# A change to a kernel

A Trainium2 kernel in raw Bass. Each change is traced through the code before it is run; then its result is given, and at the end why.

## The inputs

From the reference program:

~~~python
D_MODEL = 1024
BATCH = 1
SEQ = 1024
DEPTH = 2
DEC_BATCH = 8
DEC_SEQ = 8
PAST_LEN = 512
PAGE_SIZE = 128
N_MIXERS = 2
N_GDN = (DEPTH + 1) // 2
N_NSA = DEPTH // 2
GDN_HEADS = 8
GDN_DK = 128
GDN_DV = 128
GDN_CONV = 4
GDN_CHUNK = 64
GDN_QKV = GDN_HEADS * (2 * GDN_DK + GDN_DV)
GDN_IN = GDN_QKV + GDN_HEADS * GDN_DV + 2 * GDN_HEADS
NSA_HEADS = 16
NSA_KV_GROUPS = 2
NSA_HPG = NSA_HEADS // NSA_KV_GROUPS
NSA_DH = 64
NSA_KV_DIM = NSA_KV_GROUPS * NSA_DH
CMP_LEN = 32
CMP_STRIDE = 16
CMP_HID = 256
SEL_BLOCK = 64
SEL_TOP = 16
WINDOW = 512
Q_BLOCK = 128
NSA_IN = NSA_HEADS * NSA_DH + 6 * NSA_KV_DIM + 3 * NSA_HEADS
D_FF = ((-(-8 * D_MODEL // 3) + 255) // 256) * 256
RMS_EPS = 1e-6
L2_EPS = 1e-6
NEG_BIG = -1e30
kernel_name = 'hybrid_gdn_nsa_decoder_step'
~~~

The reference program's inputs, by name, type and shape:

~~~text
x_prompt: float32 [1, 1024, 1024]
x_sample: float32 [8, 8, 1024]
cache_nsa_kv: float32 [1, 40, 128, 4, 2, 64]
cache_nsa_win: float32 [1, 8, 512, 2, 2, 64]
state_gdn: float32 [1, 8, 8, 128, 128]
state_gdn_conv: float32 [1, 8, 3, 3072]
page_table: int32 [8, 4]
norm1_w: float32 [2, 1024]
norm2_w: float32 [2, 1024]
final_norm_w: float32 [1024]
gdn_w_in: float32 [1, 1024, 4112]
gdn_conv_w: float32 [1, 4, 3072]
gdn_A_log: float32 [1, 8]
gdn_dt_bias: float32 [1, 8]
gdn_norm_w: float32 [1, 128]
gdn_w_out: float32 [1, 1024, 1024]
nsa_w_in: float32 [1, 1024, 1840]
nsa_pe_k: float32 [1, 32, 64]
nsa_pe_v: float32 [1, 32, 64]
nsa_cmp_w1_k: float32 [1, 2048, 256]
nsa_cmp_w2_k: float32 [1, 256, 64]
nsa_cmp_w1_v: float32 [1, 2048, 256]
nsa_cmp_w2_v: float32 [1, 256, 64]
nsa_w_out: float32 [1, 1024, 1024]
ffn_w_in: float32 [2, 1024, 5632]
ffn_w_out: float32 [2, 2816, 1024]
~~~

## The kernel

This version passes the check below. Parts that the changes do not touch are left out, as marked.

~~~python
from contextlib import ExitStack
import numpy as np
import concourse.bass as bass
from concourse import mybir
F32 = mybir.dt.float32
I32 = mybir.dt.int32
ALU = mybir.AluOpType
ACT = mybir.ActivationFunctionType
AX = mybir.AxisListType
ds = bass.ds
P = 128
D = 1024
KD = D // P
TP = 1024
NB, TS = 8, 8
NS = NB * TS
NT = TP + NS
HG = 8
# ... lines 19 to 21 left out
DFF = 2816
KF = DFF // P
NH = 16
DH = 64
NPG = 4
NPHYS = 40
NCMP = 63
# ... lines 29 to 31 left out
CH = [(0, 363), (363, 363), (726, 362)]
CONST = {}
def const_table():
    cols = []
    def add(name, a):
# ... lines 37 to 66 left out
    add("s_new_add", np.where(k8 <= t, 0, NEG))
    add("s_far_add", np.where(k8 >= t, 0, NEG))
    add("eps", np.full((P, 1), EPS))
    add("eps_dk", np.full((P, 1), EPS * P))
    add("one", np.ones((P, 1)))
    return np.concatenate(cols, 1)
const_table()
NCONST = sum(w for _, w in CONST.values())
class Core:
    pass
def open_core(nc, ctx, io):
    c = Core()
# ... lines 79 to 84 stand in the diff
    c.xT = sb("xT", KD * NT)[:, :].rearrange("p (k t) -> p k t", k=KD)
    c.xn = sb("xn", KD * NT)[:, :].rearrange("p (k t) -> p k t", k=KD)
    c.xTf = c.xT.rearrange("p k t -> p (k t)")
    c.xnf = c.xn.rearrange("p k t -> p (k t)")
    c.normw = sb("normw", P)[:, :]
    c.convw = sb("convw", 96)[:, :]
    c.W = 32900
    c.work = sb("work", c.W)
    c.tail = c.W - 24 * 24 - 24 * 27 - 54 * HG
# ... lines 94 to 99 left out
    c.at = 0
    return c
def const(c, name):
    o, w = CONST[name]
    return c.ct[:, o:o + w]
def take(c, cols):
    a = c.work[:, c.at:c.at + cols]
    c.at += cols
    assert c.at <= c.W, c.at
    return a
def bank(c, b, n=1):
    return c.ps[:, 512 * b:512 * (b + n)]
def proj_acc(c, first):
    return [bank(c, first + b)[:, 0:n] for b, (_, n) in enumerate(CH)]
def proj_psum(c, slot):
    o = 1536 * slot
    return [c.ps[:, o + 512 * b:o + 512 * b + n] for b, (_, n) in enumerate(CH)]
def proj_parts(c, first):
    o = 512 * first
    two = c.ps[:, o:o + 1024].rearrange("p (b n) -> p b n", b=2)[:, :, 0:CH[1][1]]
    return [(0, CH[2][0], two), (CH[2][0], CH[2][1], c.ps[:, o + 1024:o + 1024 + CH[2][1]])]
def like(a, acc):
    return a if len(acc.shape) == 2 else a.rearrange("p (b n) -> p b n", b=2)
def sems(nc, ctx, c, *names):
    c.n += 1
    new = [nc.alloc_semaphore(f"{n}_{c.n}") for n in names]
    c.open_sems += new
# ... lines 127 to 135 stand in the diff
    rows = take(c, 9 * D).rearrange("p (t d) -> p t d", t=9)
    cv = take(c, QKV)
    vec = take(c, 4 * P)
    with ExitStack() as ctx:
        ld, ldc, tr, ev, zero, cpy = sems(nc, ctx, c, "loaded", "consts_loaded", "turned", "evacuated", "zeroed", "zero2")
        with nc.Block() as block:
            @block.sync
            def _(sp):
                sp.dma_start(c.ct[:, :], io["consts"]).then_inc(ldc, 16)
                sp.dma_start(rows[:, 0:8, :], io["x_prompt"][0].rearrange("(t p) d -> p t d", p=P)).then_inc(ld, 16)
                sp.dma_start(rows[0:NS, 8, :], io["x_sample"].rearrange("b t d -> (b t) d")).then_inc(ld, 16)
# ... lines 147 to 155 left out
            def _(pool):
                pool.memset(vec[:, :], 0.0).then_inc(zero, 1)
# ... lines 158 to 162 left out
            def _(pe):
                pe.wait_ge(ldc, 16)
                pe.wait_ge(ld, 9 * 16)
                for n, (src, dst) in enumerate(jobs):
                    if n >= 8:
                        pe.wait_ge(ev, n - 7)
                    r = src.shape[0]
                    pe.transpose(bank(c, n % 8)[:, 0:r], src, const(c, "ident")[0:r, 0:r]).then_inc(tr, 1)
            @block.vector
            def _(dve):
                for n, (src, dst) in enumerate(jobs):
                    dve.wait_ge(tr, n + 1)
                    w = dst.shape[1]
                    dve.tensor_copy(dst, bank(c, n % 8)[:, 0:w]).then_inc(ev, 1)
def norm_stage(c, which, out, base):
    nc = c.nc
    c.at = base
    sq = take(c, 2 * NT).rearrange("p (s t) -> p s t", s=2)
    rt = take(c, NT)
    with ExitStack() as ctx:
        sqr, ss, root, inv, done = sems(nc, ctx, c, "squared", "summed", "rooted", "inverted", "normed")
        acc = proj_psum(c, 0)
        with nc.Block() as block:
            @block.scalar
            def _(act):
                for k in range(KD):
                    if k >= 2:
                        act.wait_ge(ss, k - 1)
                    act.activation(sq[:, k % 2, :], c.xT[:, k, :], ACT.Square).then_inc(sqr, 1)
                act.wait_ge(ss, KD)
                for (o, w), a in zip(CH, acc):
                    act.activation(rt[:, o:o + w], a, ACT.Sqrt, bias=const(c, "eps"), scale=1.0 / D).then_inc(root, 1)
            @block.tensor
            def _(pe):
                for k in range(KD):
                    pe.wait_ge(sqr, k + 1)
                    for n, ((o, w), a) in enumerate(zip(CH, acc)):
                        mm = pe.matmul(a, const(c, "ones"), sq[:, k % 2, o:o + w], start=(k == 0), stop=(k == KD - 1))
                    mm.then_inc(ss, 1)
            @block.vector
            def _(dve):
                dve.wait_ge(root, 3)
                dve.reciprocal(rt[:, :], rt[:, :]).then_inc(inv, 1)
                dve.wait_ge(inv, 1)
                for k in range(KD):
                    dve.scalar_tensor_tensor(out=out[:, k, :], in0=c.xT[:, k, :], scalar=c.normw[:, which * 8 + k:which * 8 + k + 1],
                                             in1=rt[:, :], op0=ALU.mult, op1=ALU.mult).then_inc(done, 1)
def mm_tile(pe, dst, w, rhs, nk):
    for (o, n), a in zip(CH, dst):
# ... lines 212 to 280 stand in the diff
                        o = (i + 1) * (2 * P) + j * P
                        sp.dma_start(wb[2 * j], w_in[:, :, ds(o, P)]).then_inc(gw[j], 16)
# ... lines 283 to 299 stand in the diff
                        act.wait_ge(prod, i * 4 + 2 * j + 1)
                        for o, n, acc in proj_parts(c, 0):
                            act.activation(like(sg[:, o:o + n], acc), acc, ACT.Silu).then_inc(silu, 1)
# ... lines 303 to 308 stand in the diff
                        dve.wait_ge(silu, i * 4 + 2 * j + 3)
# ... lines 310 to 318 stand in the diff
    nc, io = c.nc, c.io
    c.at = 0
    wba = take(c, KD * 16).rearrange("p (k f) -> p k f", k=KD)
    row = take(c, 16)
    ba = take(c, 144)
    t1, t2, t3 = take(c, 72), take(c, 72), take(c, 72)
    rb = take(c, 16)
    gs, tot = take(c, 72), take(c, 72)
    par = c.par.rearrange("p (h q c) -> p q c h", h=HG, q=6)
# ... lines 328 to 330 left out
    with ExitStack() as ctx:
        ld, z, pm, step, a1, pg = sems(nc, ctx, c, "gate_inputs", "zeroed", "products", "vector_step", "scalar_step", "sums")
        with nc.Block() as block:
            @block.sync
            def _(sp):
                sp.dma_start(wba, io["gdn_w_in"][0].rearrange("(k p) f -> p k f", p=P)[:, :, 4096:4112]).then_inc(ld, 16)
                sp.dma_start(row[0:1, 0:8], io["gdn_dt_bias"]).then_inc(ld, 16)
                sp.dma_start(row[0:1, 8:16], io["gdn_A_log"]).then_inc(ld, 16)
            @block.gpsimd
            def _(pool):
                pool.memset(ba, 0.0).then_inc(z, 1)
                pool.memset(gs, 0.0).then_inc(z, 1)
                pool.memset(tot, 0.0).then_inc(z, 1)
# ... lines 344 to 359 left out
            def _(act):
                act.wait_ge(step, 4)
                act.activation(par[:, BETA], ba3[:, :, 0:8], ACT.Sigmoid).then_inc(a1, 1)
                act.activation(rb[:, 8:16], rb[:, 8:16], ACT.Exp).then_inc(a1, 1)
                act.activation(t2, t2, ACT.Exp, scale=-1.0).then_inc(a1, 1)
                act.wait_ge(a1, 3)
                act.activation(t2, t2, ACT.Ln, bias=const(c, "one")).then_inc(a1, 1)
                act.wait_ge(step, 11)
                act.activation(par[:, TAIL], v(gs), ACT.Exp).then_inc(a1, 1)
                act.activation(par[:, ETOT], v(tot), ACT.Exp).then_inc(a1, 1)
# ... lines 370 to 422 left out
    return next(FILL[k] for k in (step, step[:2], step[0], None) if k in FILL)
def step_of(count):
    done = 0
# ... lines 426 to 430 left out
def gdn_stage(c):
    nc, io = c.nc, c.io
    c.at = 0
    w = [take(c, KD * P).rearrange("p (k f) -> p k f", k=KD) for _ in range(4)]
    yT = take(c, HG * NT)
    qT, kT, vT, zT = [take(c, NT) for _ in range(4)]
    nxt = [take(c, NT) for _ in range(4)]
    cin = take(c, 3 + TP + NB * (3 + TS))
    sq = take(c, NT)
# ... lines 440 to 448 left out
    st = [st0, st1]
    w_in = io["gdn_w_in"][0].rearrange("(k p) f -> p k f", p=P)
# ... lines 451 to 472 left out
    class Turn:
        def __init__(self, parts, more):
            self.left = sorted(parts, key=lambda e: e[0]) if more else []
        def before(self, *step):
            while self.left and step_of(self.left[0][0]) <= STEPS.index(step):
                self.left.pop(0)[1]()
    with ExitStack() as ctx:
        names = ["parked", "states_loaded", "states_stored", "state_out"] + [f"w{j}_loaded" for j in range(4)]
        (parked, s0l, sns, sto, *wl) = sems(nc, ctx, c, *names)
        (pj, hist, raw, conv, sil, sqd, ssd, rooted, nconv, kq, vz, lnd) = sems(
            nc, ctx, c, "tile_projected", "history_set", "tile_copied", "conv_done", "activated",
            "squared", "summed", "root_ready", "conv_rows_kept", "key_query_ready", "gate_ready", "log_taken")
# ... lines 485 to 492 left out
        with nc.Block() as block:
# ... lines 494 to 800 left out
            def _(dve):
# ... lines 802 to 805 left out
                def conv_tap(n, j, t, settle, first=False):
# ... lines 807 to 818 left out
                    ins = dve.scalar_tensor_tensor(out=ys, in0=sview(cin, t, TS), scalar=tap, in1=ys, op0=ALU.mult, op1=ALU.add)
# ... lines 820 to 823 left out
                def normed(n, j):
                    dve.wait_ge(rooted, n * 2 + 2)
                    dve.tensor_tensor((qT, kT)[j], nxt[j], rq[j], ALU.mult).then_inc(kq, 1)
                def head(i, more):
# ... lines 828 to 840 left out
                    for gi, g in enumerate(GROUPS):
# ... lines 842 to 846 left out
                        for k in range(g["n"]):
                            gc = par(GCUM, g["c0"] + k, g["r"])
                            dve.tensor_scalar(blk(e1, g, k), ps(C, g, k), gc, 0.0, ALU.subtract, ALU.max)
                            ins = dve.tensor_scalar(blk(e2, g, k), ps(C, g, k), gc, 0.0, ALU.subtract, ALU.min)
# ... lines 851 to 913 left out
                    for b in range(NB):
                        ins = dve.scalar_tensor_tensor(out=sn[:, b * P:(b + 1) * P], in0=s0[:, b * P:(b + 1) * P], scalar=eb[:, b:b + 1],
# ... lines 916 to 941 left out
            def _(pool):
# ... lines 943 to 955 left out
                def head(i, more):
                    turn = Turn([(T_END[j], lambda j=j: conv_edges(i + 1, j, False)) for j in range(3)], more)
                    for gi, g in enumerate(GROUPS):
                        turn.before("p3", gi)
                        pool.wait_ge(v3, i * 3 + gi + 1)
                        for l, s in enumerate(g["lv"]):
# ... lines 962 to 964 left out
                            pool.tensor_tensor(grp(ml, g), grp(lt, g), mask(f"mt{s}", g), ALU.mult).then_inc(mlr, 1)
                        if gi == 1:
                            for k in range(NC):
                                if k:
                                    turn.before("kS", k)
                                turn.before("u", k)
                                turn.before("dS", k)
                    turn.before("kss")
                for j in range(3):
                    conv_edges(0, j, True)
                with pool.Fori(0, HG - 1) as i:
                    head(i, True)
# ... lines 977 to 993 stand in the diff
                    if n >= 8:
                        pe.wait_ge(ev, n - 7)
                    pe.transpose(bank(c, n % 8)[0:27, 0:P], c.newconv[:, n * 27:(n + 1) * 27], const(c, "ident")).then_inc(tr, 1)
            @block.vector
            def _(dve):
# ... lines 999 to 1029 stand in the diff
                    sp.wait_ge(ev, 8 * t + 8)
                    if t < 8:
                        sp.dma_start(io["out0"][0, t * P:(t + 1) * P, :], rows[:, t, :]).then_inc(st_, 16)
                    else:
                        sp.dma_start(io["out1"].rearrange("b t d -> (b t) d"), rows[0:NS, t, :]).then_inc(st_, 16)
                sp.wait_ge(st_, 9 * 16)
class Nsa:
    pass
def nsa_buffers(c):
    c.at = 0
    a = Nsa()
    a.qTf = take(c, HG * NT)
    a.qT = a.qTf.rearrange("p (k t) -> p k t", k=HG)
    a.kvT = take(c, 6 * NT).rearrange("p (k t) -> p k t", k=6)
    a.rows = take(c, 9 * 6 * P).rearrange("p (t f) -> p t f", t=9)
    a.gates = take(c, 9 * 48).rearrange("p (t f) -> p t f", t=9)
    a.kc = take(c, 320)
    a.vcp = take(c, P)
    a.vcs = take(c, NB * P)
    a.vnew = take(c, NB * 2 * P)
# ... lines 1050 to 1081 stand in the diff
                sp.dma_start(park, a.gates[0:NS, 8, :]).then_inc(gst, 16)
                sp.wait_ge(gst, 16)
                for gh in range(NH):
                    sp.dma_start(a.sgates[gh * TS:(gh + 1) * TS, :].rearrange("t (b r) -> t b r", b=NB),
                                 park[:, gh * 3:gh * 3 + 3].rearrange("(b t) r -> t b r", b=NB)).then_inc(vn, 16)
                sp.wait_ge(ev, len(jobs))
                for b in range(NB):
                    for n, k in enumerate((3, 5)):
                        o = (b * 2 + n) * P
                        sp.dma_start(a.vnew[0:TS, o:o + P], a.rows[b * TS:(b + 1) * TS, 8, k * P:(k + 1) * P]).then_inc(vn, 16)
                sp.dma_start(io["out2"][0, 0].rearrange("(t p) k g d -> p t (k g d)", p=P), a.rows[:, 0:8, 0:512]).then_inc(st, 16)
                sp.dma_start(io["out3"][0].rearrange("b t k g d -> (b t) (k g d)"), a.rows[0:NS, 8, 0:512]).then_inc(st, 16)
                sp.dma_start(io["out4"][0, 0].rearrange("(t p) k g d -> p t (k g d)", p=P), a.rows[:, 4:8, 512:768]).then_inc(st, 16)
                for b in range(NB):
                    sp.dma_start(io["out5"][0, b].rearrange("r k g d -> r (k g d)")[PAST - TS:PAST],
                                 a.rows[b * TS:(b + 1) * TS, 8, 512:768]).then_inc(st, 16)
                sp.wait_ge(st, 16 * (4 + NB))
                sp.wait_ge(vn, 16 * (NH + 2 * NB))
            @block.tensor
            def _(pe):
                pe.wait_ge(wl, 16)
# ... lines 1103 to 1114 left out
            def _(act):
                act.wait_ge(gm, 1)
                act.activation(a.gates[:, 0:8, :], bank(c, 0)[:, 0:384].rearrange("p (t f) -> p t f", t=8), ACT.Sigmoid).then_inc(gd, 1)
                act.activation(a.gates[0:NS, 8, :], bank(c, 0)[0:NS, 384:432], ACT.Sigmoid).then_inc(gd, 1)
            @block.vector
            def _(dve):
                for n, (t, k) in enumerate(jobs):
                    dve.wait_ge(tr, n + 1)
                    r = P if t < 8 else NS
                    dve.tensor_copy(a.rows[0:r, t, k * P:(k + 1) * P], bank(c, 1 + n % 7)[0:r, 0:P]).then_inc(ev, 1)
def compress_stage(c, a):
    nc, io = c.nc, c.io
    c.at = a.free
    NPAIR = TP // 2 + NB * PAST // 2
    NW = NPAIR // 8
    LJ = 16
    xp = take(c, 2 * (NPAIR + LJ)).rearrange("p (g n) -> p g n", g=2)
    hid = take(c, 4 * NW).rearrange("p (n m) -> p n m", n=4)
    w2 = take(c, 4 * DH).rearrange("p (k n f) -> p k n f", k=2, n=2)
    bias = take(c, 4)
    SLOTS = NB * NPG // 2
    ring = c.xnf[:, 0:SLOTS * 256].rearrange("p (s q f) -> p s q f", s=SLOTS, q=2)
    w1 = c.xnf[:, 4096:8192].rearrange("p (j f) -> p j f", j=LJ)
    pos = c.xnf[0:LJ, 8192:8192 + 2 * P].rearrange("p (k f) -> p k f", k=2)
    pool_d = io["cache_nsa_kv"][0].rearrange("n (t q) k f d -> n k t q (f d)", q=2)
    PIECES, JOBS = 4, 11
    LP = LJ // PIECES
    with ExitStack() as ctx:
        wl = sems(nc, ctx, c, *[f"w1_piece{q}_loaded" for q in range(PIECES)])
        pgl = sems(nc, ctx, c, *[f"pages{q}_loaded" for q in range(4)])
        w2l, pel, tr, kept, pm, bc, hd, om, od = sems(
            nc, ctx, c, "w2_loaded", "positions_loaded", "turned", "pairs_kept", "piece_multiplied", "bias_copied",
            "hidden_done", "out_product", "out_copied")
        with nc.Block() as block:
# ... lines 1149 to 1160 left out
            def _(pool):
                for kind in range(2):
                    for q in range(4):
                        if kind:
                            pool.wait_ge(tr, 5 + 2 * q)
                        with pool.Fori(0, 4) as i:
                            for hf in range(2):
                                page = pool.value_load(c.pages[0:1, ds(i * 2 + (q * 8 + hf), 1)], min_val=0, max_val=NPHYS - 1)
                                dst = c.xnf[hf * 64:hf * 64 + 64, ds(i * 256 + q * 1024, 256)].rearrange("p (q f) -> p q f", q=2)
# ... lines 1170 to 1227 left out
            def _(dve):
# ... lines 1229 to 1242 left out
                def keep_bias(kind):
# ... lines 1244 to 1246 left out
                    for n in range(4):
                        ins = dve.tensor_copy(bias[:, n:n + 1], bank(c, n)[:, NW:NW + 1])
# ... lines 1249 to 1261 left out
            def _(act):
                for kind in range(2):
                    act.wait_ge(bc, kind + 1)
                    if kind:
                        act.wait_ge(om, 1)
                    for n in range(4):
                        ins = act.activation(hid[:, n, :], bank(c, n)[:, 0:NW], ACT.Silu, bias=bias[:, n:n + 1])
                    ins.then_inc(hd, 1)
def prompt_attention(c, a):
    nc = c.nc
    c.at = a.free
# ... lines 1273 to 1283 left out
        w0 = max(0, i - 4)
# ... lines 1285 to 1298 left out
    S, W = 0, 1024
    with ExitStack() as ctx:
        qc, sc, mx, ex, tr, kept, okept, pv, cb, dc, mc = sems(
            nc, ctx, c, "queries_copied", "scores_done", "maxima_ready", "probs_ready", "group_turned", "group_kept", "output_kept",
            "unit_multiplied", "combined", "vector_chain", "masked")
        with nc.Block() as block:
# ... lines 1305 to 1397 left out
            def _(dve):
# ... lines 1399 to 1423 left out
                with dve.Fori(0, HG) as t:
# ... lines 1425 to 1429 left out
                    def coefficients(u):
# ... lines 1431 to 1436 left out
                        if u == 0 or u == 1:
                            settle(ins)
                            ins = dve.tensor_tensor(coef[:, o:o + 1], coef[:, o:o + 1], const(c, "row_has_cmp"), ALU.mult)
                        settle(ins)
                    def combine(u):
# ... lines 1442 to 1445 left out
                        acc = [c.ps[:, 3072 + 512 * (u % 2) + br * P + g * DH:3072 + 512 * (u % 2) + br * P + (g + 1) * DH] for br in range(3)]
# ... lines 1447 to 1470 left out
def sample_attention(c, a):
    nc, io = c.nc, c.io
    c.at = a.free
# ... lines 1474 to 1491 left out
    with ExitStack() as ctx:
        kl0, kl1, wnl, kt_, ktc, qc, sc, scp, mx, ex, cf, tr, ev, pv, cb, ot, od, vc, used = sems(
# ... lines 1494 to 1497 left out
        with nc.Block() as block:
            @block.gpsimd
            def _(pool):
                pool.sem_inc(pv, 1)
                with pool.Fori(0, NB // 2) as i:
                    for j in range(2):
                        pool.wait_ge(pv, i * 2 + 1)
                        for n in range(NPG):
                            page = pool.value_load(c.pages[0:1, ds(i * 8 + j * 4 + n, 1)], min_val=0, max_val=NPHYS - 1)
                            pool.dma_start(kv[j][:, n, :], pool_d[ds(page, 1), :, 256:512].rearrange("o p f -> p (o f)")).then_inc(kl[j], 16)
            @block.sync
            def _(sp):
                sp.dma_start(wn, win_d[0]).then_inc(wnl, 16)
                with sp.Fori(0, NB - 1) as b:
                    sp.wait_ge(pv, b + 2)
                    sp.dma_start(wn, win_d[ds(b + 1, 1)].rearrange("o p n f -> p (o n) f")).then_inc(wnl, 16)
# ... lines 1514 to 1530 left out
            def _(pe):
                with pe.Fori(0, NB // 2) as i:
                    for j in range(2):
# ... lines 1534 to 1544 left out
                        for g in range(2):
                            rows = slice(g * DH, (g + 1) * DH)
# ... lines 1547 to 1567 left out
            def _(dve):
                CHAIN = 6
                with dve.Fori(0, NB) as b:
# ... lines 1571 to 1589 left out
                    for br, (o, n) in enumerate(RANGE):
                        ins = dve.tensor_reduce(nmax[:, br:br + 1], sb[:, o:o + n], AX.X, ALU.max, negate=True)
# ... lines 1592 to 1595 left out
                    for x in range(3):
                        dve.wait_ge(tr, b * 3 + x + 1)
                        ws = [w for *_, w in GR[x]]
                        lo = 0
                        while lo < len(ws):
# ... lines 1601 to 1603 left out
                            ins = dve.tensor_copy(pts[x % 2][0:ws[lo], lo * P:hi * P], bank(c, 5 + x % 2)[0:ws[lo], lo * P:hi * P])
                            lo = hi
                        ins.then_inc(ev, 1)
                    dve.wait_ge(pv, b + 2)
                    acc = bank(c, 7)
                    settle(dve.tensor_scalar(ob[:, 0:DH], acc[:, 0:DH], coef[:, 0:1], None, ALU.mult))
                    for br in (1, 2):
                        settle(dve.scalar_tensor_tensor(out=ob[:, 0:DH], in0=acc[:, br * DH:(br + 1) * DH], scalar=coef[:, br:br + 1],
                                                        in1=ob[:, 0:DH], op0=ALU.mult, op1=ALU.add))
                    dve.tensor_copy(ob[:, DH:P], ob[:, 0:DH]).then_inc(cb, 1)
                    dve.wait_ge(ot, b + 1)
                    xo = c.xn[:, :, ds(b * TS + TP, TS)]
                    dve.tensor_copy(xo[0:DH], bank(c, 0)[0:DH, 0:NS].rearrange("p (h t) -> p h t", h=HG))
                    dve.tensor_copy(xo[DH:P], bank(c, 0)[DH:P, NS:P].rearrange("p (h t) -> p h t", h=HG)).then_inc(od, 1)
                    assert n_chain[0] == CHAIN, n_chain
            @block.scalar
            def _(act):
                with act.Fori(0, NB) as b:
                    act.wait_ge(mx, b + 1)
# ... lines 1623 to 1655 stand in the diff
        'ffn_w_in', 'ffn_w_out']
_OUTS = [(1, 1024, 1024), (8, 8, 1024), (1, 1, 1024, 4, 2, 64), (1, 8, 8, 4, 2, 64), (1, 1, 512, 2, 2, 64),
         (1, 8, 512, 2, 2, 64), (1, 1, 8, 128, 128), (1, 8, 8, 128, 128), (1, 1, 3, 3072), (1, 8, 3, 3072)]
def kernel(**inputs):
    import concourse.bacc as _bacc
    from concourse.bass_utils import run_bass_kernel_spmd as _run
    nc = _bacc.Bacc("TRN2", target_bir_lowering=False, num_devices=1)
    arrays, io = {}, {}
    for name in _INS:
        a = np.ascontiguousarray(inputs[name])
        arrays[f"in_{name}_dram"] = a
        io[name] = nc.dram_tensor(f"in_{name}_dram", a.shape, mybir.dt.from_np(a.dtype), kind="ExternalInput").ap()
    table = const_table()
    arrays["in_consts_dram"] = table
    io["consts"] = nc.dram_tensor("in_consts_dram", table.shape, F32, kind="ExternalInput").ap()
    for i, shape in enumerate(_OUTS):
        io[f"out{i}"] = nc.dram_tensor(f"out_{i}_dram", shape, F32, kind="ExternalOutput").ap()
# ... lines 1673 to 1675 left out
~~~

## The check

Each version is built for the chip and then run in the instruction-level simulator with its race detector on. The run must end, and the outputs must be finite and agree with the reference within bounds. A version can fail by a data race, a semaphore race, a deadlock, NaN or inf, wrong values, a read of memory that it has not written, or a refusal by the build. The simulator fills memory that was never written with NaN and refuses most reads of bytes that still belong to an earlier tile.

## Change 1, to the kernel above

~~~diff
--- before.py
+++ after.py
@@ -79,6 +79,7 @@
     c.nc, c.io = nc, io
     c.n = 0
     c.open_sems = []
+    c.in_flight = []
     def sb(name, cols):
         return ctx.enter_context(nc.sbuf_tensor(name, [P, cols], F32))
     c.ct = sb("consts", NCONST)
@@ -127,9 +128,9 @@
     return new
 def recycle_semaphores(c):
     c.nc.all_engine_barrier()
-    c.nc.clear_and_free_semaphores(c.open_sems)
+    c.nc.clear_and_free_semaphores([s for s in c.open_sems if s not in c.in_flight])
     c.nc.all_engine_barrier()
-    c.open_sems = []
+    c.open_sems = list(c.in_flight)
 def load_stage(c):
     nc, io = c.nc, c.io
     c.at = 0
@@ -212,69 +213,160 @@
         for k in range(nk):
             mm = pe.matmul(a, w[:, k, :], rhs[:, k, o:o + n], start=(k == 0), stop=(k == nk - 1))
     return mm
-def proj_stage(c, nk, tiles, src, rhs, wbuf, evac):
+class Norm:
+    def __init__(self, which, ssq, sq):
+        self.which, self.ssq, self.sq = which, ssq, sq
+def normalise(c, dve, p, j, inv, n, done):
+    o, w = CH[j]
+    dve.reciprocal(p.sq[:, o:o + w], p.sq[:, o:o + w]).then_inc(inv, 1)
+    dve.wait_ge(inv, n)
+    for k in range(KD):
+        dve.scalar_tensor_tensor(out=c.xn[:, k, o:o + w], in0=c.xT[:, k, o:o + w], scalar=c.normw[:, p.which * 8 + k:p.which * 8 + k + 1],
+                                 in1=p.sq[:, o:o + w], op0=ALU.mult, op1=ALU.mult).then_inc(done, 1)
+def square_sum(c, pe, p, j, b):
+    o, w = CH[j]
+    pe.matmul(bank(c, b)[:, 0:w], const(c, "ones"), p.ssq[:, o:o + w], start=True, stop=False)
+    return pe.matmul(bank(c, b)[:, 0:w], const(c, "ones"), p.sq[:, o:o + w], start=False, stop=True)
+def root_of(c, act, p, j, b):
+    o, w = CH[j]
+    return act.activation(p.sq[:, o:o + w], bank(c, b)[:, 0:w], ACT.Sqrt, bias=const(c, "eps"), scale=1.0 / D)
+def mm_first(c, pe, p, dst, w, normed, summed):
+    for j, ((o, n), a) in enumerate(zip(CH, dst)):
+        if j == 1:
+            square_sum(c, pe, p, 2, 6).then_inc(summed, 1)
+        for k in range(KD):
+            if j:
+                pe.wait_ge(normed, KD * (j - 1) + k + 1)
+            mm = pe.matmul(a, w[:, k, :], c.xn[:, k, o:o + n], start=(k == 0), stop=(k == KD - 1))
+    return mm
+def out_stage(c, nk, src, rhs, wbuf, wl, issued, p, after=None, back=None):
     nc = c.nc
+    npc = len(src(0, 0))
+    half = KD // 2 - 1
     with ExitStack() as ctx:
-        w0, w1, mm0, mm1, free0, free1 = sems(
-            nc, ctx, c, "w0_loaded", "w1_loaded", "tile0_done", "tile1_done", "tile0_taken", "tile1_taken")
-        wl, mmd, free = (w0, w1), (mm0, mm1), (free0, free1)
-        npc = len(src(0, 0))
+        mm0, mm1, free0, free1, last, upd, sqd, added, summed, root, inv, done = sems(
+            nc, ctx, c, "tile0_done", "tile1_done", "tile0_taken", "tile1_taken", "last_tile_chunk", "last_rows_updated", "rows_squared",
+            "squares_added", "squares_summed", "rooted", "inverted", "normed")
+        mmd, free = (mm0, mm1), (free0, free1)
         with nc.Block() as block:
             @block.sync
             def _(sp):
-                for j in range(2):
+                for j in range(issued, 2):
                     for dst, s in src(j, j):
                         sp.dma_start(dst, s).then_inc(wl[j], 16)
-                with sp.Fori(0, tiles // 2 - 1) as i:
+                with sp.Fori(0, half) as i:
                     for j in range(2):
                         sp.wait_ge(mmd[j], i + 1)
                         for dst, s in src(2 * i + 2 + j, j):
                             sp.dma_start(dst, s).then_inc(wl[j], 16)
+                if after:
+                    after(sp, mmd[0])
             @block.tensor
             def _(pe):
-                with pe.Fori(0, tiles // 2) as i:
+                def tile(i, j):
+                    pe.wait_ge(wl[j], (i + 1) * (16 * npc))
+                    pe.wait_ge(free[j], i * 2 + 1)
+                    mm_tile(pe, proj_psum(c, j), wbuf[j], rhs, nk).then_inc(mmd[j], 1)
+                with pe.Fori(0, half) as i:
                     for j in range(2):
-                        pe.wait_ge(wl[j], (i + 1) * (16 * npc))
-                        pe.wait_ge(free[j], i * 2 + 1)
-                        mm_tile(pe, proj_psum(c, j), wbuf[j], rhs, nk).then_inc(mmd[j], 1)
+                        tile(i, j)
+                tile(half, 0)
+                pe.wait_ge(wl[1], (half + 1) * (16 * npc))
+                pe.wait_ge(free[1], half * 2 + 1)
+                for j, ((o, n), a) in enumerate(zip(CH, proj_psum(c, 1))):
+                    for k in range(nk):
+                        if j and k == nk // 2:
+                            pe.wait_ge(added, KD)
+                            pe.wait_ge(sqd, KD - 1 + j)
+                            square_sum(c, pe, p, j - 1, 5 + j).then_inc(summed, 1)
+                        mm = pe.matmul(a, wbuf[1][:, k, :], rhs[:, k, o:o + n], start=(k == 0), stop=(k == nk - 1))
+                    mm.then_inc(last, 1)
             @block.vector
             def _(dve):
+                dve.memset(p.ssq, 0.0).then_inc(added, 1)
                 for j in range(2):
                     dve.sem_inc(free[j], 1)
-                with dve.Fori(0, tiles // 2) as i:
+                if back is not None:
+                    dve.wait_ge(back, 16)
+                def tile(i, j):
+                    dve.wait_ge(mmd[j], i + 1)
+                    for o, n, acc in proj_parts(c, 3 * j):
+                        x = like(c.xTf[:, ds((2 * i + j) * NT + o, n)], acc)
+                        dve.tensor_tensor(x, x, acc, ALU.add).then_inc(free[j], 1)
+                    dve.wait_ge(added, i * 2 + j + 1)
+                    dve.wait_ge(sqd, i * 2 + j + 1)
+                    dve.tensor_tensor(p.ssq, p.ssq, p.sq, ALU.add).then_inc(added, 1)
+                def last_rows(j):
+                    o, n = CH[j]
+                    dve.wait_ge(last, j + 1)
+                    dve.tensor_tensor(c.xT[:, KD - 1, o:o + n], c.xT[:, KD - 1, o:o + n], proj_psum(c, 1)[j], ALU.add).then_inc(upd, 1)
+                with dve.Fori(0, half) as i:
                     for j in range(2):
-                        dve.wait_ge(mmd[j], i + 1)
-                        for ins in evac(dve, i * 2 + j, proj_parts(c, 3 * j)):
-                            ins.then_inc(free[j], 1)
-def out_stage(c, nk, src, rhs, wbuf):
-    def evac(dve, m, parts):
-        for o, n, acc in parts:
-            x = like(c.xTf[:, ds(m * NT + o, n)], acc)
-            yield dve.tensor_tensor(x, x, acc, ALU.add)
-    proj_stage(c, nk, KD, src, rhs, wbuf, evac)
-def ffn_stages(c, layer):
+                        tile(i, j)
+                tile(half, 0)
+                last_rows(0)
+                last_rows(1)
+                dve.wait_ge(upd, 1)
+                dve.wait_ge(root, 1)
+                normalise(c, dve, p, 0, inv, 1, done)
+                last_rows(2)
+            @block.scalar
+            def _(act):
+                def tile(i, j):
+                    act.wait_ge(free[j], i * 2 + 3)
+                    act.wait_ge(added, i * 2 + j + 1)
+                    act.activation(p.sq, c.xTf[:, ds((2 * i + j) * NT, NT)], ACT.Square).then_inc(sqd, 1)
+                with act.Fori(0, half) as i:
+                    for j in range(2):
+                        tile(i, j)
+                tile(half, 0)
+                act.wait_ge(added, KD)
+                for j, (o, n) in enumerate(CH):
+                    act.wait_ge(upd, j + 1)
+                    act.activation(p.sq[:, o:o + n], c.xT[:, KD - 1, o:o + n], ACT.Square).then_inc(sqd, 1)
+                    if j < 2:
+                        act.wait_ge(summed, j + 1)
+                        root_of(c, act, p, j, 6 + j).then_inc(root, 1)
+def ffn_buffers(c):
+    c.at = 0
+    f = Nsa()
+    f.hid = take(c, KF * NT)
+    low = c.at
+    f.sg = take(c, NT)
+    f.wb = [take(c, KD * P).rearrange("p (k f) -> p k f", k=KD) for _ in range(4)]
+    first = take(c, KF * P)
+    c.at = low
+    f.ssq, f.sq = take(c, NT), take(c, NT)
+    second = take(c, KF * P)
+    f.wo = [a.rearrange("p (k f) -> p k f", k=KF) for a in (first, second)]
+    f.late = f.wo[0]
+    return f
+def ffn_first_weights(c, layer):
+    f = ffn_buffers(c)
+    sem = sems(c.nc, None, c, *[f"{a}{j}" for a in ("gate_w_loaded", "up_w_loaded") for j in range(2)])
+    c.in_flight = sem
+    w_in = c.io["ffn_w_in"][layer].rearrange("(k p) f -> p k f", p=P)
+    def issue(sp, tile_done):
+        for j in range(2):
+            sp.dma_start(f.wb[2 * j], w_in[:, :, j * P:(j + 1) * P]).then_inc(sem[j], 16)
+            sp.dma_start(f.wb[2 * j + 1], w_in[:, :, DFF + j * P:DFF + (j + 1) * P]).then_inc(sem[2 + j], 16)
+    return sem, issue
+def ffn_stages(c, layer, pre, before, which, after):
     nc, io = c.nc, c.io
-    c.at = 0
-    hid = take(c, KF * NT)
+    f = ffn_buffers(c)
+    hid, sg, wb, wo = f.hid, f.sg, f.wb, f.wo
     hid3 = hid.rearrange("p (k t) -> p k t", k=KF)
-    hbase = c.at
-    norm_stage(c, 2 + layer, c.xn, 0)
-    c.at = hbase
-    sg = take(c, NT)
-    wb = [take(c, KD * P).rearrange("p (k f) -> p k f", k=KD) for _ in range(4)]
     w_in = io["ffn_w_in"][layer].rearrange("(k p) f -> p k f", p=P)
     w_out = io["ffn_w_out"][layer].rearrange("(k p) f -> p k f", p=P)
     with ExitStack() as ctx:
-        names = [f"{a}{j}" for a in ("gate_w_loaded", "up_w_loaded") for j in range(2)]
-        gw0, gw1, uw0, uw1 = sems(nc, ctx, c, *names)
-        gmm, umm, silu, prod = sems(nc, ctx, c, "gate_done", "up_done", "silu_done", "hidden_done")
-        gw, uw = (gw0, gw1), (uw0, uw1)
+        gw, uw = pre[0:2], pre[2:4]
+        gmm, umm, silu, prod, ow0, ow1, normed, summed, root, inv = sems(
+            nc, ctx, c, "gate_done", "up_done", "silu_done", "hidden_done", "out_w0_loaded", "out_w1_loaded", "normed", "squares_summed",
+            "rooted", "inverted")
         with nc.Block() as block:
             @block.sync
             def _(sp):
-                for j in range(2):
-                    sp.dma_start(wb[2 * j], w_in[:, :, j * P:(j + 1) * P]).then_inc(gw[j], 16)
-                    sp.dma_start(wb[2 * j + 1], w_in[:, :, DFF + j * P:DFF + (j + 1) * P]).then_inc(uw[j], 16)
+                sp.dma_start(wo[0], w_out[:, :, 0:P]).then_inc(ow0, 16)
                 with sp.Fori(0, KF // 2 - 1) as i:
                     for j in range(2):
                         sp.wait_ge(umm, i * 2 + j + 1)
@@ -283,17 +375,26 @@
                         sp.dma_start(wb[2 * j + 1], w_in[:, :, ds(o + DFF, P)]).then_inc(uw[j], 16)
             @block.tensor
             def _(pe):
-                with pe.Fori(0, KF // 2) as i:
+                def pair(i, j, first):
+                    pe.wait_ge(gw[j], (i + 1) * 16)
+                    pe.wait_ge(silu, i * 4 + 2 * j + 1)
+                    if first:
+                        mm_first(c, pe, before, proj_psum(c, 0), wb[0], normed, summed).then_inc(gmm, 1)
+                    else:
+                        mm_tile(pe, proj_psum(c, 0), wb[2 * j], c.xn, KD).then_inc(gmm, 1)
+                    pe.wait_ge(uw[j], (i + 1) * 16)
+                    pe.wait_ge(prod, i * 4 + 2 * j + 1)
+                    mm_tile(pe, proj_psum(c, 1), wb[2 * j + 1], c.xn, KD).then_inc(umm, 1)
+                pair(0, 0, True)
+                pair(0, 1, False)
+                with pe.Fori(1, KF // 2) as i:
                     for j in range(2):
-                        pe.wait_ge(gw[j], (i + 1) * 16)
-                        pe.wait_ge(silu, i * 4 + 2 * j + 1)
-                        mm_tile(pe, proj_psum(c, 0), wb[2 * j], c.xn, KD).then_inc(gmm, 1)
-                        pe.wait_ge(uw[j], (i + 1) * 16)
-                        pe.wait_ge(prod, i * 4 + 2 * j + 1)
-                        mm_tile(pe, proj_psum(c, 1), wb[2 * j + 1], c.xn, KD).then_inc(umm, 1)
+                        pair(i, j, False)
             @block.scalar
             def _(act):
                 act.sem_inc(silu, 1)
+                act.wait_ge(summed, 1)
+                root_of(c, act, before, 2, 6).then_inc(root, 1)
                 with act.Fori(0, KF // 2) as i:
                     for j in range(2):
                         act.wait_ge(gmm, i * 2 + j + 1)
@@ -303,6 +404,9 @@
             @block.vector
             def _(dve):
                 dve.sem_inc(prod, 1)
+                normalise(c, dve, before, 1, inv, 1, normed)
+                dve.wait_ge(root, 1)
+                normalise(c, dve, before, 2, inv, 2, normed)
                 with dve.Fori(0, KF // 2) as i:
                     for j in range(2):
                         dve.wait_ge(umm, i * 2 + j + 1)
@@ -310,9 +414,9 @@
                         for o, n, acc in proj_parts(c, 3):
                             dve.tensor_tensor(like(hid[:, ds((i * 2 + j) * NT + o, n)], acc), like(sg[:, o:o + n], acc), acc,
                                               ALU.mult).then_inc(prod, 1)
-    flat = c.xnf
-    wo = [flat[:, j * KF * P:(j + 1) * KF * P].rearrange("p (k f) -> p k f", k=KF) for j in range(2)]
-    out_stage(c, KF, lambda m, j: [(wo[j], w_out[:, :, ds(m * P, P)])], hid3, wo)
+    p = Norm(which, f.ssq, f.sq)
+    out_stage(c, KF, lambda m, j: [(wo[j], w_out[:, :, ds(m * P, P)])], hid3, wo, (ow0, ow1), 1, p, after)
+    return p
 BETA, NBETA, GCUM, TAIL, ETOT, LOGA = range(6)
 NPAR = 6 * 9
 def gate_stage(c):
@@ -977,17 +1081,21 @@
                 head(HG - 1, False)
     c.at = 0
     conv_rows = take(c, QKV)
+    c.at = (HG + 6) * NT
+    wo = [take(c, KD * P).rearrange("p (k f) -> p k f", k=KD) for _ in range(2)]
+    p = Norm(2, take(c, NT), take(c, NT))
+    w_out = io["gdn_w_out"][0].rearrange("(k p) f -> p k f", p=P)
     with ExitStack() as ctx:
-        back, tr, ev, st_ = sems(nc, ctx, c, "residual_back", "turned", "evacuated", "conv_stored")
+        back, tr, ev, st_, ow0, ow1 = sems(nc, ctx, c, "residual_back", "turned", "evacuated", "conv_stored", "out_w0_loaded", "out_w1_loaded")
         with nc.Block() as block:
             @block.sync
             def _(sp):
+                sp.dma_start(wo[0], w_out[:, :, 0:P]).then_inc(ow0, 16)
+                sp.dma_start(wo[1], w_out[:, :, P:2 * P]).then_inc(ow1, 16)
                 sp.dma_start(c.xTf, park).then_inc(back, 16)
                 sp.wait_ge(ev, 24)
                 sp.dma_start(io["out8"][0, 0], conv_rows[0:3, :]).then_inc(st_, 16)
                 sp.dma_start(io["out9"][0].rearrange("b r f -> (b r) f"), conv_rows[3:27, :]).then_inc(st_, 16)
-                sp.wait_ge(st_, 32)
-                sp.wait_ge(back, 16)
             @block.tensor
             def _(pe):
                 for n in range(24):
@@ -999,31 +1107,47 @@
                 for n in range(24):
                     dve.wait_ge(tr, n + 1)
                     dve.tensor_copy(conv_rows[0:27, n * P:(n + 1) * P], bank(c, n % 8)[0:27, 0:P]).then_inc(ev, 1)
-    wo = [conv_rows[:, j * 1024:(j + 1) * 1024].rearrange("p (k f) -> p k f", k=KD) for j in range(2)]
-    w_out = io["gdn_w_out"][0].rearrange("(k p) f -> p k f", p=P)
-    out_stage(c, KD, lambda m, j: [(wo[j], w_out[:, :, ds(m * P, P)])], yT.rearrange("p (k t) -> p k t", k=HG), wo)
-def final_stage(c):
+    pre, issue = ffn_first_weights(c, 0)
+    def after(sp, tile_done):
+        sp.wait_ge(st_, 32)
+        issue(sp, tile_done)
+    out_stage(c, KD, lambda m, j: [(wo[j], w_out[:, :, ds(m * P, P)])], yT.rearrange("p (k t) -> p k t", k=HG), wo, (ow0, ow1), 2, p,
+              after, back)
+    return p, pre
+def final_stage(c, before):
     nc, io = c.nc, c.io
-    norm_stage(c, 4, c.xn, 0)
     c.at = 0
     rows = take(c, 9 * D).rearrange("p (t d) -> p t d", t=9)
     jobs = [(t, k) for t in range(9) for k in range(KD)]
     with ExitStack() as ctx:
-        tr, ev, st_ = sems(nc, ctx, c, "turned", "evacuated", "rows_stored")
+        tr, ev, st_, normed, summed, root, inv = sems(nc, ctx, c, "turned", "evacuated", "rows_stored", "normed", "squares_summed", "rooted",
+                                                      "inverted")
         with nc.Block() as block:
             @block.tensor
             def _(pe):
+                square_sum(c, pe, before, 2, 6).then_inc(summed, 1)
+                pe.wait_ge(root, 1)
                 for n, (t, k) in enumerate(jobs):
                     if n >= 8:
                         pe.wait_ge(ev, n - 7)
                     r = P if t < 8 else NS
+                    reach = next(j for j, (o, w) in enumerate(CH) if t * P + r <= o + w)
+                    if reach:
+                        pe.wait_ge(normed, KD * (reach - 1) + k + 1)
                     pe.transpose(bank(c, n % 8)[0:r, 0:P], c.xn[:, k, t * P:t * P + r], const(c, "ident")).then_inc(tr, 1)
             @block.vector
             def _(dve):
+                normalise(c, dve, before, 1, inv, 1, normed)
+                dve.wait_ge(root, 1)
+                normalise(c, dve, before, 2, inv, 2, normed)
+            @block.scalar
+            def _(act):
+                act.wait_ge(summed, 1)
+                root_of(c, act, before, 2, 6).then_inc(root, 1)
                 for n, (t, k) in enumerate(jobs):
-                    dve.wait_ge(tr, n + 1)
+                    act.wait_ge(tr, n + 1)
                     r = P if t < 8 else NS
-                    dve.tensor_copy(rows[0:r, t, k * P:(k + 1) * P], bank(c, n % 8)[0:r, 0:P]).then_inc(ev, 1)
+                    act.activation(rows[0:r, t, k * P:(k + 1) * P], bank(c, n % 8)[0:r, 0:P], ACT.Copy).then_inc(ev, 1)
             @block.sync
             def _(sp):
                 for t in range(9):
@@ -1050,32 +1174,99 @@
     a.sgates = take(c, NB * 3)
     a.free = c.at
     return a
-def nsa_project(c, a):
+def nsa_weights(c):
+    f = ffn_buffers(c)
+    flat = f.late.rearrange("p k f -> p (k f)")
+    return [flat[:, j * D:(j + 1) * D].rearrange("p (k f) -> p k f", k=KD) for j in range(2)], flat[:, 2 * D:2 * D + KD * 48].rearrange(
+        "p (k f) -> p k f", k=KD)
+def nsa_query_weights(c, wb, m, j):
+    w_in = c.io["nsa_w_in"][0].rearrange("(k p) f -> p k f", p=P)
+    return [(wb[j][:, :, g * DH:(g + 1) * DH], w_in[:, :, ds(m * DH + g * HG * DH, DH)]) for g in range(2)]
+def nsa_first_weights(c):
+    wb, wg = nsa_weights(c)
+    sem = sems(c.nc, None, c, "query_w0_loaded", "query_w1_loaded", "gate_w_loaded")
+    c.in_flight = sem
+    def issue(sp, tile_done):
+        sp.wait_ge(tile_done, KD // 2)
+        for j in range(2):
+            for dst, s in nsa_query_weights(c, wb, j, j):
+                sp.dma_start(dst, s).then_inc(sem[j], 16)
+        sp.dma_start(wg, c.io["nsa_w_in"][0].rearrange("(k p) f -> p k f", p=P)[:, :, 1792:1840]).then_inc(sem[2], 16)
+    return sem, issue
+def nsa_project(c, a, pre, before):
     nc, io = c.nc, c.io
-    c.at = a.free
     w_in = io["nsa_w_in"][0].rearrange("(k p) f -> p k f", p=P)
-    wb = [take(c, KD * P).rearrange("p (k f) -> p k f", k=KD) for _ in range(2)]
-    wg = take(c, KD * 48).rearrange("p (k f) -> p k f", k=KD)
-    def q_src(m, j):
-        return [(wb[j][:, :, g * DH:(g + 1) * DH], w_in[:, :, ds(m * DH + g * HG * DH, DH)]) for g in range(2)]
-    def q_evac(dve, m, parts):
-        for o, n, acc in parts:
-            yield dve.tensor_scalar(like(a.qTf[:, ds(m * NT + o, n)], acc), acc, DH ** -0.5, None, ALU.mult)
-    proj_stage(c, KD, HG, q_src, c.xn, wb, q_evac)
+    wb, wg = nsa_weights(c)
+    qw0, qw1, wl = pre
+    wq = (qw0, qw1)
     kvf = a.kvT.rearrange("p k t -> p (k t)")
-    def kv_evac(dve, m, parts):
-        for o, n, acc in parts:
-            yield dve.tensor_copy(like(kvf[:, ds(m * NT + o, n)], acc), acc)
-    proj_stage(c, KD, 6, lambda m, j: [(wb[j], w_in[:, :, ds(m * P + D, P)])], c.xn, wb, kv_evac)
+    NQ, NK = HG // 2, 3
+    with ExitStack() as ctx:
+        mm0, mm1, free0, free1, kw0, kw1, normed, summed, root, inv = sems(
+            nc, ctx, c, "tile0_done", "tile1_done", "tile0_taken", "tile1_taken", "kv_w0_loaded", "kv_w1_loaded", "normed", "squares_summed",
+            "rooted", "inverted")
+        mmd, free, wk = (mm0, mm1), (free0, free1), (kw0, kw1)
+        with nc.Block() as block:
+            @block.sync
+            def _(sp):
+                with sp.Fori(0, NQ - 1) as i:
+                    for j in range(2):
+                        sp.wait_ge(mmd[j], i + 1)
+                        for dst, s in nsa_query_weights(c, wb, 2 * i + 2 + j, j):
+                            sp.dma_start(dst, s).then_inc(wq[j], 16)
+                with sp.Fori(0, NK) as i:
+                    for j in range(2):
+                        sp.wait_ge(mmd[j], i + NQ)
+                        sp.dma_start(wb[j], w_in[:, :, ds(i * (2 * P) + (D + j * P), P)]).then_inc(wk[j], 16)
+            @block.tensor
+            def _(pe):
+                def query(i, j, first):
+                    pe.wait_ge(wq[j], i * 32 + 32)
+                    pe.wait_ge(free[j], i * 2 + 1)
+                    if first:
+                        mm_first(c, pe, before, proj_psum(c, j), wb[j], normed, summed).then_inc(mmd[j], 1)
+                    else:
+                        mm_tile(pe, proj_psum(c, j), wb[j], c.xn, KD).then_inc(mmd[j], 1)
+                query(0, 0, True)
+                query(0, 1, False)
+                with pe.Fori(1, NQ) as i:
+                    for j in range(2):
+                        query(i, j, False)
+                with pe.Fori(0, NK) as i:
+                    for j in range(2):
+                        pe.wait_ge(wk[j], i * 16 + 16)
+                        pe.wait_ge(free[j], i * 2 + (NQ * 2 + 1))
+                        mm_tile(pe, proj_psum(c, j), wb[j], c.xn, KD).then_inc(mmd[j], 1)
+            @block.scalar
+            def _(act):
+                act.wait_ge(summed, 1)
+                root_of(c, act, before, 2, 6).then_inc(root, 1)
+            @block.vector
+            def _(dve):
+                for j in range(2):
+                    dve.sem_inc(free[j], 1)
+                normalise(c, dve, before, 1, inv, 1, normed)
+                dve.wait_ge(root, 1)
+                normalise(c, dve, before, 2, inv, 2, normed)
+                with dve.Fori(0, NQ) as i:
+                    for j in range(2):
+                        dve.wait_ge(mmd[j], i + 1)
+                        for o, n, acc in proj_parts(c, 3 * j):
+                            dve.tensor_scalar(like(a.qTf[:, ds((i * 2 + j) * NT + o, n)], acc), acc, DH ** -0.5, None,
+                                              ALU.mult).then_inc(free[j], 1)
+                with dve.Fori(0, NK) as i:
+                    for j in range(2):
+                        dve.wait_ge(mmd[j], i + (NQ + 1))
+                        for o, n, acc in proj_parts(c, 3 * j):
+                            dve.tensor_copy(like(kvf[:, ds((i * 2 + j) * NT + o, n)], acc), acc).then_inc(free[j], 1)
     park = nc.dram_tensor("decode_gates", (NS, 48), F32).ap()
     jobs = [(t, k) for t in range(9) for k in range(6)]
     with ExitStack() as ctx:
-        wl, gm, gd, tr, ev, gst, vn, st = sems(nc, ctx, c, "gate_w_loaded", "gates_multiplied", "gates_done", "turned", "evacuated",
+        gm, gd, tr, ev, gst, vn, st = sems(nc, ctx, c, "gates_multiplied", "gates_done", "turned", "evacuated",
                                                "gates_parked", "new_rows_placed", "rows_stored")
         with nc.Block() as block:
             @block.sync
             def _(sp):
-                sp.dma_start(wg, w_in[:, :, 1792:1840]).then_inc(wl, 16)
                 sp.dma_start(io["out5"][0].rearrange("b r k g d -> b r (k g d)")[:, 0:PAST - TS],
                              io["cache_nsa_win"][0].rearrange("b r k g d -> b r (k g d)")[:, TS:PAST]).then_inc(st, 16)
                 sp.wait_ge(gd, 2)
@@ -1623,33 +1814,37 @@
                     for br, (o, n) in enumerate(RANGE):
                         ins = act.activation(pb[:, o:o + n], sb[:, o:o + n], ACT.Exp, bias=nmax[:, br:br + 1], accum_out=rsum[:, br:br + 1])
                     ins.then_inc(ex, 1)
-def nsa_layer(c):
-    norm_stage(c, 1, c.xn, 0)
+def nsa_layer(c, pre, before):
     a = nsa_buffers(c)
-    nsa_project(c, a)
+    nsa_project(c, a, pre, before)
     compress_stage(c, a)
     prompt_attention(c, a)
     sample_attention(c, a)
-    c.at = a.free
+    c.at = 0
     wb = [take(c, KD * P).rearrange("p (k f) -> p k f", k=KD) for _ in range(2)]
+    p = Norm(3, take(c, NT), take(c, NT))
     w_out = c.io["nsa_w_out"][0]
     def src(m, j):
         return [(wb[j][g * DH:(g + 1) * DH, :, :],
                  w_out[g * 512:(g + 1) * 512, ds(m * P, P)].rearrange("(h d) f -> d h f", d=DH)) for g in range(2)]
-    out_stage(c, KD, src, c.xn, wb)
+    wl = sems(c.nc, None, c, "out_w0_loaded", "out_w1_loaded")
+    nxt, issue = ffn_first_weights(c, 1)
+    out_stage(c, KD, src, c.xn, wb, wl, 0, p, issue)
+    return p, nxt
 def hybrid_decoder_kernel(nc, io):
     with ExitStack() as ctx:
         c = open_core(nc, ctx, io)
         load_stage(c)
         norm_stage(c, 0, c.xn, 0)
         gate_stage(c)
-        gdn_stage(c)
-        ffn_stages(c, 0)
+        p, pre = gdn_stage(c)
+        nsa_pre, issue = nsa_first_weights(c)
+        p = ffn_stages(c, 0, pre, p, 1, issue)
         recycle_semaphores(c)
-        nsa_layer(c)
+        p, pre = nsa_layer(c, nsa_pre, p)
         recycle_semaphores(c)
-        ffn_stages(c, 1)
-        final_stage(c)
+        p = ffn_stages(c, 1, pre, p, 4, None)
+        final_stage(c, p)
 _INS = ['x_prompt', 'x_sample', 'cache_nsa_kv', 'cache_nsa_win', 'state_gdn', 'state_gdn_conv', 'page_table',
         'norm1_w', 'norm2_w', 'final_norm_w', 'gdn_w_in', 'gdn_conv_w', 'gdn_A_log', 'gdn_dt_bias', 'gdn_norm_w', 'gdn_w_out',
         'nsa_w_in', 'nsa_pe_k', 'nsa_pe_v', 'nsa_cmp_w1_k', 'nsa_cmp_w2_k', 'nsa_cmp_w1_v', 'nsa_cmp_w2_v', 'nsa_w_out',
~~~

### Trace

1. Hunks in order.
- `c.in_flight` is added; `recycle_semaphores` now skips it and keeps it in `open_sems`.
- `proj_stage` goes. `Norm`, `normalise`, `square_sum`, `root_of` and `mm_first` arrive. `out_stage` gains a scalar stream and banks 6 and 7, and now allocates 12 semaphores.
- `ffn_buffers` gives a new layout of `work`; `ffn_first_weights` issues four loads one stage early; `ffn_stages` takes `pre`, `before`, `which` and `after`.
- The GDN tail moves `wo`, adds `p`, and drops the waits on `st_` and `back` from its block.
- `final_stage` normalises chunks 1 and 2 itself and evacuates on the scalar engine.
- `nsa_project` uses early weights in `f.late` and merges queries and kv into one block; `nsa_layer` places `wb` and `p` at 0.

2. Columns of `work`. `hid` is 22*1088 = 0..23936, `sg` ..25024, `wb` ..29120, `first` ..31936, under 32900. From `low`: `ssq` 23936..25024, `sq` ..26112, `second` ..28928. So `wo[0]` (29120..31936) is clear of `wb`, and its load inside the FFN block is free of it. `wo[1]` overlaps `wb`, but is loaded by `for j in range(issued, 2)` with issued 1, in the next block. `c.tail` is 31244, under `wo[0]`'s end; it serves the 24*24 columns, the 24*27 conv rows and the gate parameters, whose printed readers are finished before the FFN block.

3. GDN tail. `conv_rows` 0..3072, `yT` 4096..12800, `wo` 15232..17280, `ssq`/`sq` 17280..19456. None overlap, nor do the FFN weights at 25024..29120. Whether state stores still read 15232.. lies in left-out lines. Who waits for the removed `back`? `dve.wait_ge(back, 16)` precedes the first touch of xT. The scalar engine's xT read needs `free[j] >= i*2 + 3`, incremented by the vector engine after that wait. `st_` is waited by `after` before the block in which `hid` overwrites `conv_rows`.

4. `out_stage` counts, half = 3. `free[j]` is 1 plus 2 per tile. PE tile (0,j) waits 1, (2,j) waits 5, (3,0) waits 7; three earlier tiles give 7. The last tile waits `free[1] >= 7`, met likewise. `wl[1]` needs 4*16*npc; sync loads tiles 0/1, then 2..7, which is four per slot. Each reload waits for `mmd[j]`, so one tile's loads per semaphore are in flight.
Square chain: memset gives added 1. Tile n: ACT waits `added >= n+1`, DVE waits `added` and `sqd >= n+1`, then adds. For n=0: 1, then sqd 1, added 2. For n=6: ACT waits free[0] 9 = 1+8 and added 7; added ends at 8 = KD. `p.sq` is never rewritten before DVE has added it.

5. Does the last tile cycle? PE chunk 0 raises `last` to 1; DVE updates, upd 1; ACT squares, sqd 8. PE in chunk 1 at k = nk//2 waits added 8 and sqd 8, sums into bank 6, summed 1; ACT roots bank 6 into sq chunk 0. PE finishes chunk 1, last 2, upd 2, sqd 9; PE in chunk 2 sums into bank 7; ACT roots `6 + j` = 7. Nothing waits backwards. DVE reaches `root >= 1` only after `last_rows(1)`, needing last 2, which PE reaches independently. The interleaved groups lie in banks 4/6 and 5/7, so `start=True` clears another bank's bits, as the Trainium skill's PSUM page describes zero regions. DVE reads bank 3+j after `last >= j+1`, while PE is on a later bank.

6. Does `normalise` of chunk 0 destroy the operand of the NSA projection, where rhs is `c.xn`? It writes columns 0..363. All tiles' chunk 0 reads are finished at last 1, and DVE has passed `dve.wait_ge(last, 2)`. PE still reads only 363 onward. Disjoint. Its xT reads: row 7 through `dve.wait_ge(upd, 1)`; rows 0-6 through free, ACT, sqd. Both same-engine reads are backed by waits.

7. FFN block start. `mm_first` chunk 0 uses normalised xn. Before chunk 1, `square_sum(..., 2, 6)` reads sq chunk 2 squared in the previous block; ACT roots after `summed`, DVE waits `root`. Matmul k of chunk 1 waits normed 1..8, of chunk 2 9..16; two normalise calls give 16. `inv` waits are 1 then 2. ACT blocks on summed, PE needs silu 1 from `sem_inc` and gw 16 from the early load. No cycle. Pair (0,1) waits silu 3, gw[1] 16; pair (1,0) waits gw[0] 32, loaded after umm 1.
Does `hid` overwrite `before`? Layer 0: 17280 falls in hid tile 15; layer 1: 2048 falls in tile 1. DVE writes tile 1 after umm 2, after the PE sum and both normalises. Ordered.

8. NSA early weights: 2*1024+384 = 2432 within 2816, at 29120..31552. The issue waits `tile_done >= 4`, the last use of `wo[0]`. `before.sq` at 25024..26112 overlaps `a.vnew` (24048..26096); that is filled only in the second block, while the first writes `qTf` and `kvT`, up to 15232. Safe.
Queries: wq waits 32..128, from 1 early + 3 loop loads of 32. Kv loads wait mmd 4,5,6; PE waits free 9,11,13 and wk 16,32,48; DVE waits mmd 5,6,7. Totals are 7 tiles per slot. Agreement. `wg` is kept until `pe.wait_ge(wl, 16)`.

9. NSA output: `wb` 0..2048 and p 2048..4224 lie over the dead queries. The layer-1 FFN weights at 25024 lie over finished attention buffers. Norm indices go 2, 1, 3, 4, the former order.

10. Recycling. `in_flight` at the first recycle is the three NSA semaphores; the first FFN set has been fully waited for and is cleared. At the second it is the layer-1 FFN set; the NSA ones are still in `open_sems` and go. No pending count is cleared. The printed first segment grows by roughly 20 semaphores; its full total cannot be formed from the printed lines.

11. Final stage. t=0,1 need chunk 0; t=2 ends at 384, so reach 1; t=5 ends at 768, reach 2. Waits are k+1 and 8+k+1, covering the lower chunk too. Bank 6 is transposed into at n=6 only after `pe.wait_ge(root, 1)`. ev waits n-7 are met by ACT. `rows` ends at 9216, below `before` at 23936. The copies are fp32 PSUM to SBUF on the scalar engine, legal by the PSUM page's access table.

12. Every suspicion traced closes. The riskiest new access is the xn write by `normalise` in the NSA output stage while PE still reads xn; `dve.wait_ge(last, j + 1)` in `last_rows(1)` closes it. Residual risk sits in unseen GDN lines, in the semaphore total, and in transfers in flight over the recycle barrier. The forecast is a pass.

Verdict before the run: it passes the check (chance of passing: 84 in 100).

### Result

The version passed the check. It also gave the right result on a Trainium2 chip.

## Why change 1 passed

A near version failed with a data race:

~~~text
RaceCondition: Single-core race (core 0)
WRITE(work) without proper synchronization with prior op READ(work) which is DVE instruction #1332, but this WRITE is only synchronized with DVE instructions through #1328. The current op is SDMA packets on HWDGE queue of SP (qSPDynamicHW) engines 0,1,2,3,4,5,6,7,8,9,10,11,12,13,14,15 (#81 on engine 0).
Prior Instruction I-3506 : DVE TensorTensor wait:S[rows_squared_12]>=R[DVE_tmp_3502] out=[dt.float32@work_set+23808:[[32900, 128], [1, 1088]]] in=[dt.float32@work_set+23808:[[32900, 128], [1, 1088]], dt.float32@work_set+24896:[[32900, 128], [1, 1088]]] op=AluOpType.add  update:S[squares_added_12]++1
[cut]
~~~

From that version to this one:

~~~diff
--- before.py
+++ after.py
@@ -393,7 +393,7 @@
             @block.scalar
             def _(act):
+                act.sem_inc(silu, 1)
                 act.wait_ge(summed, 1)
                 root_of(c, act, before, 2, 6).then_inc(root, 1)
-                act.sem_inc(silu, 1)
                 with act.Fori(0, KF // 2) as i:
                     for j in range(2):
@@ -404,8 +404,8 @@
             @block.vector
             def _(dve):
+                dve.sem_inc(prod, 1)
                 normalise(c, dve, before, 1, inv, 1, normed)
                 dve.wait_ge(root, 1)
                 normalise(c, dve, before, 2, inv, 2, normed)
-                dve.sem_inc(prod, 1)
                 with dve.Fori(0, KF // 2) as i:
                     for j in range(2):
@@ -1082,5 +1082,5 @@
     c.at = 0
     conv_rows = take(c, QKV)
-    c.at = (HG + 12) * NT
+    c.at = (HG + 6) * NT
     wo = [take(c, KD * P).rearrange("p (k f) -> p k f", k=KD) for _ in range(2)]
     p = Norm(2, take(c, NT), take(c, NT))
~~~

The weak point is the early FFN weight load. In the GDN output stage, `after` waits only `sp.wait_ge(st_, 32)` and then calls `issue`, which ignores `tile_done`. `f.wb[0]` is therefore written while the vector and scalar engines still use `p.ssq` and `p.sq`, and no semaphore orders the load after their last uses (the `mmd` waits in the stream before it cover only earlier tiles). Only disjoint columns protect them.

`c.at = (HG + 6) * NT` gives 15232, so `wo` is 15232..17280, `ssq` 17280..18368 and `sq` 18368..19456. The early weights start at 25024, after `hid` (23936 columns) and `sg` (1088).

With `c.at = (HG + 12) * NT` the start is 21760: `wo` ends at 23808, `ssq` is 23808..24896 and `sq` 24896..25984. `wb[0]` is 25024..26048 and covers all but the first 128 columns of `sq`. The message shows this `add`, with output and one input at `work_set+23808` and the other input at 24896, both 1088 wide, and an SP queue write that is not ordered after it. The write's address is cut off; it is likely the load of `f.wb[0]`, the only early weight buffer that meets `sq`.

The rule, that a DMA write must be ordered after earlier reads of its bytes, comes from the message; the addresses come from the code. The moved `sem_inc` lines do not touch these bytes.

The trace in hindsight. Step 3 decided it: `ssq`/`sq` at 17280..19456 with the FFN weights at 25024..29120, the very separation that the near version lacks. Step 12 ranked another access as riskiest, the `xn` write by `normalise`, which `dve.wait_ge(last, j + 1)` does order.

Recounted without a difference: the layouts of steps 2, 3 and 8, the `free`, `added`, `sqd`, `normed`, `wq` and `wk` counts, and the chunk reaches of step 11.

Step 3 left the GDN state stores to left-out lines and step 10 left the semaphore total unformed; the passing run settles both for the checker, along with the transfers in flight over the recycle barrier, and the chip run gave the right result.

To carry over. When a weight load is moved into an earlier stage without waiting for that stage's compute, add up the column range of its destination and of every buffer that the stage still uses, scratch included. If they meet, look for a wait between the last read and the load.
